# A change to a kernel

A Trainium2 kernel in Tile. Each change is traced through the code before it is run; then its result is given, and at the end why.

## The inputs

From the reference program:

~~~python
D_MODEL = 1024
BATCH = 1
SEQ = 256
DEPTH = 2
PLE_DIM = 256
BLOCK_Q = 128
DIFF_HEADS = 4
DIFF_DK = 64
DIFF_DV = 2 * DIFF_DK
RET_HEADS = 4
RET_DK = 64
RET_DV = 128
RET_CHUNK = 128
FOX_HEADS = 16
FOX_DH = D_MODEL // FOX_HEADS
REL_BUCKETS = 32
REL_MAX_DIST = 128
N_GROUPS = 4
EXPERTS_PER_GROUP = 4
N_EXPERTS = N_GROUPS * EXPERTS_PER_GROUP
TOP_K = 2
D_FF_EXPERT = D_MODEL // 2
DEEPNORM_ALPHA = (2 * DEPTH) ** 0.25
DEEPNORM_BETA = (8 * DEPTH) ** -0.25
LN_EPS = 1e-5
ROPE_BASE = 10000.0
A_QK = DIFF_HEADS * 2 * DIFF_DK
A_V = DIFF_HEADS * DIFF_DV
B_QK = RET_HEADS * RET_DK
B_V = RET_HEADS * RET_DV
EVEN_IN = 2 * A_QK + A_V + 2 * B_QK + 2 * B_V
EVEN_OUT = A_V + B_V
ODD_IN = 3 * FOX_HEADS * FOX_DH + FOX_HEADS
kernel_name = "hybrid_diffattn_retnet_fox_groupmoe"
~~~

The reference program's inputs, by name, type and shape:

~~~text
x: float32 [1, 256, 1024]
p: float32 [2, 1, 256, 256]
rel_bias: float32 [32, 4]
router_w: float32 [1024, 16]
even_w_in: float32 [1, 1024, 3072]
even_w_out: float32 [1, 1024, 1024]
even_lambda: float32 [1, 4, 64]
even_diff_norm: float32 [1, 128]
even_ret_norm: float32 [1, 128]
odd_w_in: float32 [1, 1024, 3088]
odd_b_forget: float32 [1, 16]
odd_w_out: float32 [1, 1024, 1024]
ln_mix_g: float32 [2, 1024]
ln_mix_b: float32 [2, 1024]
ln_ffn_g: float32 [2, 1024]
ln_ffn_b: float32 [2, 1024]
moe_w_gate: float32 [2, 16, 1024, 512]
moe_w_up: float32 [2, 16, 1024, 512]
moe_w_down: float32 [2, 16, 512, 1024]
ple_proj: float32 [2, 256, 1024]
ple_gate: float32 [2, 1024, 1024]
~~~

## The kernel

This version passes the check below. Parts that the changes do not touch are left out, as marked.

~~~python
import math
from contextlib import ExitStack
import numpy as np
import concourse.bass as bass
import concourse.tile as tile
from concourse import mybir
from concourse._compat import with_exitstack
F32 = mybir.dt.float32
FR = mybir.dt.float32r
BF = mybir.dt.bfloat16
F16 = mybir.dt.float16
I32 = mybir.dt.int32
U32 = mybir.dt.uint32
AF = mybir.ActivationFunctionType
OP = mybir.AluOpType
AX = mybir.AxisListType
XSLOT = (0, 1, 4), (3, 0, 4)
D = 1024
S = 256
FF = 512
NE = 16
CAP = 64
ALPHA = 4.0 ** 0.25
EPS = 1e-5
UP = 1024.0
LAM_INIT = 0.8 - 0.6 * math.exp(-0.3 * 0)
NEG = -1e30
DEPTH = 2
NBUF = 18
# ... lines 30 to 36 stand in the diff
EARLY = [("pg", DEPTH - 1, 0, 0), ("pg", DEPTH - 1, 0, 1), ("pg", DEPTH - 1, 1, 0)]
def moe_steps(l):
    def down(p, fh=(0, 1)):
        return [("d", l, e, h) for h in fh for e in UNITS[p]]
# ... lines 41 to 49 stand in the diff
    for fh in range(2):
        out += down(LAST, (fh,))
        if l == DEPTH - 1 and fh == 0:
            out += EARLY
    out.append(("pp", l, 1))
    i = out.index(("u", l, 2, 1))
    return out[:i] + out[i + 2:i + 8] + out[i:i + 2] + out[i + 8:]
def plan():
    out = []
    for l in range(DEPTH):
        if l == 0:
            cols = [0, 512, 1536, 1024, 2048, 2560]
            out += [("ein", c, kh) for c in cols for kh in range(2)]
        else:
            def qk(g):
                return [("oqk", g, kh) for kh in range(2)]
            def v(h):
                return [("ov", h, kh) for kh in range(2)]
            out += qk(0) + v(0) + qk(1) + v(1) + qk(2) + qk(3)
        out += [("wo", l, kh, nh) for kh in range(2) for nh in range(2)]
        out += moe_steps(l)
        out += [k for k in [("pg", l, nh, kh) for nh in range(2) for kh in range(2)] if k not in EARLY]
    return out
PLAN = plan()
NCHUNK = len(PLAN)
def stored():
    moe = [(n, l, e, h) for l in range(DEPTH) for e in range(NE) for n in "gud" for h in range(2)]
    return moe + [k for k in PLAN if k not in set(moe)]
STORED = stored()
AT = {k: i for i, k in enumerate(STORED)}
PLACE = {}
for _l in range(DEPTH):
    _i = PLAN.index(("g", _l, 0, 0))
    for _j, _p in PLACES.items():
        if (_l, _j) != (DEPTH - 1, 79):
            PLACE[_i + _j] = _p
def piece(inp, key):
    n = key[0]
    def kn(w, k0, c0, nk=4, nc=512):
        return w[k0 * 128:(k0 + nk) * 128, c0:c0 + nc].reshape(nk, 128, nc).transpose(1, 0, 2)
    if n == "ein":
        a = kn(inp["even_w_in"][0], 4 * key[2], key[1])
    elif n == "oqk":
        w = inp["odd_w_in"][0]
        g, kh = key[1:]
        a = np.concatenate([kn(w, 4 * kh, 256 * g, nc=256), kn(w, 4 * kh, 1024 + 256 * g, nc=256)], axis=2)
    elif n == "ov":
        a = kn(inp["odd_w_in"][0], 4 * key[2], 2048 + 512 * key[1])
    elif n == "wo":
        w = inp["even_w_out"][0] if key[1] == 0 else inp["odd_w_out"][0]
        a = kn(w, 4 * key[2], 512 * key[3])
    elif n in "gu":
        a = kn(inp["moe_w_gate" if n == "g" else "moe_w_up"][key[1], key[2]], 4 * key[3], 0)
    elif n == "d":
        a = kn(inp["moe_w_down"][key[1], key[2]], 2 * key[3], 0, nk=2, nc=1024)
    elif n == "pp":
        a = np.concatenate([kn(inp["ple_proj"][key[1]], 0, 512 * key[2], nk=2)] * 2, axis=1)
    else:
        a = kn(inp["ple_gate"][key[1]], 4 * key[3], 512 * key[2])
# ... lines 109 to 136 left out
    c[:, C_R:C_R + 96] = (r[:, None] % 32) == (np.arange(96)[None] % 32)
    inv = (10000.0 ** (-np.arange(32, dtype=np.float32) / 32)).astype(np.float32)
    ang = np.arange(256, dtype=np.float32)[:, None] * inv[None]
    cos, sin = np.cos(ang), np.sin(ang)
    ct = np.concatenate([cos, cos], 1).reshape(2, 128, 64)
    st = np.concatenate([-sin, sin], 1).reshape(2, 128, 64)
    c[:, C_CT:C_CT + 128] = ct.transpose(1, 0, 2).reshape(128, 128)
    c[:, C_ST:C_ST + 128] = st.transpose(1, 0, 2).reshape(128, 128)
    e = np.zeros((33, 384), np.float32)
    b = t5_buckets()
    for m in range(384):
        dd = 255 - m
        if dd >= 0:
            e[b[dd], m] = 1
        else:
            e[32, m] = NEG
    lg = np.log1p(-np.exp2(-5.0 - np.arange(4, dtype=np.float64)))
    rel = np.arange(256)[None, :] - r[:, None]
    dt = np.where(rel[:, None, :] >= 0, np.exp(np.maximum(rel, 0)[:, None, :] * lg[None, :, None]), 0.0) * 0.125
    return c, e, dt.astype(np.float32).reshape(128, 1024)
P_MG, P_MB, P_FG, P_FB, P_DG, P_RG, P_BF, P_RW, P_WF, P_END = 0, 16, 32, 48, 64, 65, 66, 67, 323, 579
def params(inp):
    p = np.zeros((128, P_END), np.float32)
    def col(a):
        return a.reshape(2, 8, 128).transpose(2, 0, 1).reshape(128, 16)
    p[:, P_MG:P_MG + 16] = col(inp["ln_mix_g"])
    p[:, P_MB:P_MB + 16] = col(inp["ln_mix_b"])
    p[:, P_FG:P_FG + 16] = col(inp["ln_ffn_g"])
    p[:, P_FB:P_FB + 16] = col(inp["ln_ffn_b"])
    p[:, P_DG] = inp["even_diff_norm"][0]
    p[:, P_RG] = inp["even_ret_norm"][0]
    for i in range(3):
        p[32 * i:32 * i + 16, P_BF] = inp["odd_b_forget"][0]
    rw, wf = (p[:, a:a + 256].reshape(128, 8, 32) for a in (P_RW, P_WF))
    rw[:, :, :16] = inp["router_w"].reshape(8, 128, 16).transpose(1, 0, 2)
    wf[:, :, :16] = inp["odd_w_in"][0][:, 3072:].reshape(8, 128, 16).transpose(1, 0, 2)
    return p
@with_exitstack
def trunk(ctx: ExitStack, tc, w, xT_d, pT_d, prm_d, rows_d, rb_d, cst_d, e_d, dt_d, out):
    nc = tc.nc
    PE, ACT, DVE, POOL = nc.tensor, nc.scalar, nc.vector, nc.gpsimd
    const = ctx.enter_context(tc.tile_pool(name="const", bufs=1))
    big = ctx.enter_context(tc.tile_pool(name="big", bufs=1))
    wp = ctx.enter_context(tc.tile_pool(name="wp", bufs=NBUF * CUT))
    wsp = ctx.enter_context(tc.tile_pool(name="wsp", bufs=NSPL))
    small = ctx.enter_context(tc.tile_pool(name="small", bufs=2))
    psum = ctx.enter_context(tc.tile_pool(name="psum", bufs=4, space=bass.MemoryType.PSUM))
    dram = ctx.enter_context(tc.tile_pool(name="dram", bufs=1, space=bass.MemoryType.DRAM))
    def bank(tag, dt=F32):
        return psum.tile([128, 512], dt, name=tag, tag=tag)
    ahead = {}
    pos = [0]
    def room(n=4):
        return [wp.tile([128, 2048 // CUT], F32, name="wt", tag="wt") for _ in range(n * CUT // 4)]
    def quarters(t):
        return [x[:, j:j + 512] for x in t for j in range(0, x.shape[-1], 512)]
    ranked = {}
    def source(key, c):
# ... lines 195 to 200 stand in the diff
        for _ in range(n):
            i = pos[0]
            if i >= NCHUNK:
                return
            place = PLACE.get(i)
            if place == "split":
                t = [wsp.tile([128, 512], F32, name="wt", tag=g) for g in ("whi", "wlo") for _ in range(2)]
            elif place is None:
                t = room(2 if PLAN[i][0] == "pp" else 4)
            elif place == "late":
                t = [late[0].tile([128, 2048], F32, name="wt", tag="late")]
            else:
                t = [slot(XSLOT[PLAN[i][1]][place], "wt", shape=(128, 2048))]
            c = 0
            for part in t:
                n = part.shape[-1]
                m = 512 if PLAN[i][0] == "d" and PLAN[i][2] in UNITS[LAST] and PLAN[i][3] else n
                for j in range(0, n, m):
                    nc.sync.dma_start(out=part[:, j:j + m], in_=source(PLAN[i], slice(c + j, c + j + m)))
                c += n
            t = quarters(t)
            ahead[PLAN[i]] = t
            pos[0] += 1
    def take(key, drop=True):
        while key not in ahead:
            fetch()
        return ahead.pop(key) if drop else ahead[key]
    late = [None]
    stay = const.tile([128, C_END - C_STAY], F32, name="stay")
    prm = const.tile([128, P_END], F32, name="prm")
    def slot(i, name, dt=F32, shape=(128, 8, S)):
        return big.tile(list(shape), dt, name=name, tag=f"s{i}")
    tmp = slot(2, "tmp", shape=(128, 2048))
    lam_p = tmp[:, 1024:1280]
    em = tmp[0:33, 1280:1664]
    bt = tmp[0:4, 1664:2048]
    cst = tmp[:, 1280:2048]
    rb = const.tile([33, 4], F32, name="rb")
    scr = dram.tile([4, 384], F32, name="scr")
    sap = scr[:, :]
    brev = tmp[:, 0:1024].rearrange("p (h k) -> p h k", h=4)
    x0 = slot(4, "x0")
    for i in range(2):
        ahead[PLAN[i]] = quarters(room())
    pos[0] = 2
    for k in range(8):
        if k < 2 or k % 2 == 0:
            k2 = slice(k, k + (2 if k else 1) - k % 2)
            nc.sync.dma_start(out=x0[:, k2, :], in_=xT_d[:, k2, :])
        c = (k % 4) * 512
        nc.sync.dma_start(out=ahead[PLAN[k // 4]][k % 4], in_=w[AT[PLAN[k // 4]], :, c:c + 512])
    nc.sync.dma_start(out=rb, in_=rb_d)
    nc.sync.dma_start(out=em, in_=e_d)
    mhalf = const.tile([128, 8], F32, name="mhalf")
    DVE.memset(mhalf, -0.5)
    warm = const.tile([128, 1], F32, name="warm")
    def preload(after=None):
        with tc.issue_after(after.ins) if after else ExitStack():
# ... lines 259 to 270 left out
    def centred(l):
# ... lines 272 to 274 left out
        for i, p in enumerate((P_MG, P_MB)):
            DVE.tensor_tensor(gb[:, :, 16 * i:16 * i + 16], rw[:, :, 0:16],
                              prm[:, p + 8 * l:p + 8 * l + 8][:, :, None].to_broadcast([128, 8, 16]), op=OP.mult)
        DVE.tensor_reduce(sums, gb.rearrange("p k e -> p e k"), axis=AX.X, op=OP.add)
        o = bank("w")
        PE.matmul(o[:, 0:32], lhsT=ones, rhs=sums, start=True, stop=True)
        DVE.tensor_copy(rc, o[:, 16:32])
        DVE.scalar_tensor_tensor(rw[:, :, 16:32], o[:, None, 0:16].to_broadcast([128, 8, 16]), -1.0 / D,
# ... lines 283 to 285 left out
    def split(hi, lo, src, after=None, eng=None, first=None):
# ... lines 287 to 291 left out
    def part(key, j, *how):
        if (key, j) not in parted:
            if held and not how:
                how = held.pop(0)
            parted[key, j] = wsplit(take(key, drop=j == 3)[j], *how)
        return parted[key, j]
# ... lines 298 to 300 left out
    def early(keys, after):
        for key in keys:
            for j in range(4):
                t = wp.tile([128, 2048 // CUT], FR, name="wf", tag="wt")
                hi, lo = t[:, 0:512], t[:, 512:1024]
                after = split(hi, lo, take(key, drop=j == 3)[j], after[1], None, after[0])
                parted[key, j] = hi, lo
# ... lines 308 to 337 left out
    def layer_norm_T(acc, dst, g0, b0, two, n2=None, residual=None, parts=None, copies=None, parting=None):
        st = [small.tile([128, 2, 6], F32, name="lnst") for _ in range(2)]
        pw = []
        m2 = small.tile([128, 2, 2], F32, name="lnmv", bufs=1)
        v2, r2, nm = [small.tile([128, 2], F32, name=n, bufs=1) for n in ("lnve", "lnrs", "lnnm")]
        def bn(tt, nh):
            DVE.bn_stats(st[tt][:, nh, :], acc[tt][nh])
        def stats(tt):
# ... lines 346 to 348 left out
            i = DVE.tensor_scalar(v2[:, tt], m2[:, tt, 1], EPS / ALPHA ** 2, 1.0 if parts else UP ** -2, op0=OP.add,
# ... lines 350 to 358 left out
        def own(tt):
            return [two.tile([128, 512], F32, name="tok", tag=("a", "aT", "sT", "sT")[2 * tt + nh], bufs=1 + tt)
# ... lines 361 to 366 left out
        def transposed(src, j):
            pt = bank("w").rearrange("p (b t) -> p b t", b=4)
# ... lines 369 to 381 left out
        def turn_parts(tok):
            at = [(0, 0), (1, 0), (1, 1), (2, 0), (2, 1), (3, 0), (3, 1), (4, 0)]
            pts = [bank("w" if i < 4 else "acc").rearrange("p (b t) -> p b t", b=2) for i in range(5)]
# ... lines 385 to 435 left out
        z = [two.tile([128, 512], F32, name="tok", tag="sT") for _ in range(2)]
# ... lines 437 to 451 left out
        lt, _ = logits_T(rw, [dst], ((0, 128), (128, 256)))
# ... lines 453 to 475 left out
    def logits_T(w32, xs, tiles=((0, S),)):
        o = bank("w")
# ... lines 478 to 486 left out
    def even(x2, y2, acc):
        with ExitStack() as es:
            one = es.enter_context(tc.tile_pool(name="ev1", bufs=1))
            two = es.enter_context(tc.tile_pool(name="ev2", bufs=2))
# ... lines 491 to 493 left out
            def heads_T(dst, c0, scale):
                keys = [("ein", c0, kh) for kh in range(2)]
                bk = [bank("acc") for _ in range(2)]
# ... lines 497 to 501 left out
            pb = bank("w")
# ... lines 503 to 519 left out
            def a_scores(h):
                t = two.tile([128, 2, 384], F32, name="t")
                sb = [bank("w") for _ in range(2)]
# ... lines 523 to 538 left out
                ri = two.tile([128, 2, 2], F32, name="ri", bufs=4)
# ... lines 540 to 546 left out
                pt = bank("w")
# ... lines 548 to 553 left out
            def tok(c0, then={}):
                keys = [("ein", c0, kh) for kh in range(2)]
                bk = [bank("acc") for _ in range(2)]
# ... lines 557 to 573 left out
            for i in range(2):
                o = bank("w")
# ... lines 576 to 582 left out
            for tt in range(2):
# ... lines 584 to 586 left out
                DVE.tensor_tensor(rot[:, tt, :].rearrange("p (h d) -> p h d", d=64), q3,
                                  ctb[:, None, :].to_broadcast([128, 8, 64]), op=OP.mult)
                sw = rot[:, 2 + tt, :].rearrange("p (h d) -> p h d", d=64)
                for i in range(2):
                    DVE.tensor_tensor(sw[:, :, 32 * i:32 * i + 32], q3[:, :, 32 - 32 * i:64 - 32 * i],
                                      stb[:, None, 32 * i:32 * i + 32].to_broadcast([128, 8, 32]), op=OP.mult)
# ... lines 593 to 599 left out
            for i in range(2):
                pt = bank("w").rearrange("p (b t) -> p b t", b=2)
# ... lines 602 to 607 left out
            vb_sb, sg = vg[:, 0:2, :], vg[:, 2:4, :]
# ... lines 609 to 614 left out
            for b in range(2):
                sb = [bank("w") for _ in range(2)]
# ... lines 617 to 633 left out
            DVE.tensor_scalar(gs[:, 0:1], prm[:, P_DG:P_DG + 1], (1.0 - LAM_INIT) / ALPHA, None, op0=OP.mult)
            DVE.tensor_scalar(gs[:, 1:2], prm[:, P_RG:P_RG + 1], 1.0 / ALPHA, None, op0=OP.mult)
            def to_yT(src, k0, g, tt):
                pt = bank("w").rearrange("p (b t) -> p b t", b=4)
# ... lines 638 to 644 left out
            def a_val(tt):
                o = bank("w")
# ... lines 647 to 662 left out
                DVE.tensor_tensor(y.rearrange("p (h d) -> p h d", h=4), o.rearrange("p (h d) -> p h d", h=4),
                                  sc[:, :, None].to_broadcast([128, 4, 128]), op=OP.mult)
                return y
            yb = []
            def b_val(tt):
                o = bank("w")
# ... lines 669 to 691 left out
            for tt in range(2):
                ACT.activation(sg[:, tt, :], gb[tt], AF.Silu)
            x = whole(x2, (POOL, 0, 2), (POOL, 2, 4), (POOL, 4, 6), (POOL, 6, 8))
            for tt in range(2):
                DVE.tensor_tensor(yb[tt], yb[tt], sg[:, tt, :], op=OP.mult)
# ... lines 697 to 708 left out
    def out_proj(l, x, y2, acc, kh, nh, k0=0, k1=4):
        if not acc:
            for tt in range(2):
                acc.append([bank("acc") for _ in range(2)])
# ... lines 713 to 725 left out
    def odd(x2, x, y2, acc):
        with ExitStack() as es:
            one = es.enter_context(tc.tile_pool(name="od1", bufs=1))
            two = es.enter_context(tc.tile_pool(name="od2", bufs=2))
# ... lines 730 to 736 left out
            def forget():
                pz = bank("w")
                PE.matmul(pz[0:96, 0:256], lhsT=sumr, rhs=zt.pop(), start=True, stop=True)
                bf = prm[0:96, P_BF:P_BF + 1]
                az, mz = [two.tile([128, 384], F32, name="z", tag="p", bufs=4)[0:96, 0:256] for _ in range(2)]
# ... lines 742 to 748 left out
                part = two.tile([128, 384], BF, name="z", tag="p", bufs=4)[0:96, 0:256]
# ... lines 750 to 759 left out
            def values(vh):
                keys = [("ov", vh, kh) for kh in range(2)]
                bk = [bank("acc") for _ in range(2)]
# ... lines 763 to 766 left out
            def qk_proj(g, then={}):
                keys = [("oqk", g, kh) for kh in range(2)]
                bk = [bank("acc") for _ in range(2)]
# ... lines 770 to 775 left out
            def scores(g, b, q, k):
                sb = [bank("w") for _ in range(2)]
# ... lines 778 to 783 left out
                for i in range(2):
                    h = 4 * g + 2 * b + i
                    s = sb[i]
                    PE.matmul(s[:, 0:256], lhsT=sel[:, h:h + 1].to_broadcast([96, 128]), rhs=cum3, start=False, stop=True,
                              skip_group_check=True)
                    PE.matmul(s[:, 256:384], lhsT=sel[:, h:h + 1].to_broadcast([96, 128]), rhs=cum3[:, 0:128], start=False, stop=True,
                              skip_group_check=True)
                    nm = two.tile([128, 2], F32, name="nm", bufs=4)
                    p = two.tile([128, 384], F32, name="p", bufs=4)
# ... lines 793 to 795 left out
                    rs = two.tile([128, 2], F32, name="rs", bufs=4)
# ... lines 797 to 799 left out
                    ri = two.tile([128, 2], F32, name="ri", bufs=4)
# ... lines 801 to 805 left out
            def turn(ps):
                for i in range(2):
                    pt = bank("w")
# ... lines 809 to 816 left out
            def values_T(g, b, pT):
                o = bank("w")
# ... lines 819 to 826 left out
                ACT.activation(yh[:, blk, :], o[:, 0:256], AF.Copy, scale=1.0 / ALPHA)
                DVE.scalar_tensor_tensor(yl[:, blk, :], o[:, 0:256], 1.0 / ALPHA, yh[:, blk, :],
# ... lines 829 to 874 left out
    def router(l, lt, rstd, finish, keep, residual, two):
        lb = bank("w")
        lg = lb[:, 0:32].rearrange("p (t e) -> p t e", t=2)
        for tt in range(2):
            lm = PE.matmul(lg[:, tt, :], lhsT=lt[:, tt * 128:(tt + 1) * 128], rhs=sumr[:, 16 * tt:16 * tt + 16], start=True, stop=True)
        def new(shape, name, dt=F32):
            return small.tile([128] + shape, dt, name=name, bufs=1)
        lq = new([16], "r_lq")
        DVE.scalar_tensor_tensor(lq, lg[:, 1, :], rstd, rc, op0=OP.mult, op1=OP.add)
        nm = new([2], "r_nm")
        ex = new([2, 16], "r_e")
        rs = new([2], "r_rs")
        for tt, t in ((0, lg[:, 0, :]), (1, lq)):
            DVE.tensor_reduce(nm[:, tt:tt + 1], t, axis=AX.X, op=OP.max, negate=True)
            i = ACT.activation(ex[:, tt, :], t, AF.Exp, bias=nm[:, tt:tt + 1], accum_out=rs[:, tt:tt + 1])
        with tc.issue_after(lm.ins):
            residual(3, 8)
        rest = finish(i)
        residual(8, 12)
        e4 = ex.rearrange("p t (g a) -> p (t g) a", g=4)
        sm = new([8, 6], "r_sm")
        DVE.tensor_tensor(sm[:, :, 0:2], e4[:, :, 0:2], e4[:, :, 2:4], op=OP.add)
        DVE.tensor_tensor(sm[:, :, 2:4], e4[:, :, 0:4:2], e4[:, :, 1:4:2], op=OP.add)
        DVE.tensor_tensor(sm[:, :, 4:5], e4[:, :, 0:1], e4[:, :, 3:4], op=OP.add)
        DVE.tensor_tensor(sm[:, :, 5:6], e4[:, :, 1:2], e4[:, :, 2:3], op=OP.add)
        gs = new([2, 4], "r_gs")
        DVE.tensor_reduce(gs.rearrange("p t g -> p (t g)"), sm, axis=AX.X, op=OP.max)
        gm, g2 = new([2], "r_gm"), new([2], "r_g2")
        c4, o1 = new([2, 4], "r_c4"), new([2, 4], "r_o1")
        DVE.tensor_reduce(gm, gs, axis=AX.X, op=OP.max)
        for tt in range(2):
            DVE.scalar_tensor_tensor(c4[:, tt, :], gs[:, tt, :], gm[:, tt:tt + 1], w4, op0=OP.is_equal, op1=OP.mult)
        DVE.tensor_reduce(g2, c4, axis=AX.X, op=OP.max)
        DVE.tensor_tensor(o1, c4, g2[:, :, None].to_broadcast([128, 2, 4]), op=OP.subtract)
        pm = new([8, 4], "r_pm")
        DVE.scalar_tensor_tensor(pm, o1.rearrange("p t g -> p (t g)")[:, :, None].to_broadcast([128, 8, 4]), 2.0, e4,
                                 op0=OP.mult, op1=OP.add)
        pm2 = pm.rearrange("p (t g) a -> p t (g a)", t=2)
        m8, x8 = new([2, 8], "r_m8"), new([2, 8], "r_x8", U32)
        for tt in range(2):
            DVE.max(out=m8[:, tt, :], in_=pm2[:, tt, :])
        for tt in range(2):
            DVE.max_index(out=x8[:, tt, :], in_max=m8[:, tt, :], in_values=pm2[:, tt, :])
        eq = new([2, 2, 16], "r_eq")
        for tt in range(2):
            DVE.tensor_tensor(eq[:, tt], i16[:, None, :].to_broadcast([128, 2, 16]),
                              x8[:, tt, 0:2, None].to_broadcast([128, 2, 16]), op=OP.is_equal)
        M = keep.tile([128, 2, 16], BF, name="r_M")
        DVE.tensor_tensor(M, eq[:, :, 0, :], eq[:, :, 1, :], op=OP.add)
        pp = bank("w")
        pv = pp[:, 0:32].rearrange("p (t e) -> p t e", t=2)
        PE.matmul(pv[:, 0, :], lhsT=strictb, rhs=M[:, 0, :], start=True, stop=True)
        PE.matmul(pv[:, 1, :], lhsT=onesb, rhs=M[:, 0, :], start=True, stop=False)
        pm = PE.matmul(pv[:, 1, :], lhsT=strictb, rhs=M[:, 1, :], start=False, stop=True)
        with tc.issue_after(pm.ins):
            residual(12, 16)
        pos = keep.tile([128, 2, 16], F32, name="r_pos")
        DVE.scalar_tensor_tensor(pos, pv, 1.0, M, op0=OP.add, op1=OP.mult)
        cnt = pp[:, 32:48]
        for tt in range(2):
            PE.matmul(cnt, lhsT=onesb, rhs=M[:, tt, :], start=tt == 0, stop=tt == 1)
# ... lines 936 to 946 stand in the diff
                              in_[:, :, None, FIXED:].to_broadcast([128, 2, NS, NS]), op=OP.mult)
            DVE.tensor_reduce(out[:, :, FIXED:], prod, axis=AX.X, op=OP.add)
        def order(behind):
            with tc.issue_after(behind):
                DVE.tensor_copy(load, cnt)
                DVE.scalar_tensor_tensor(key[:, 0, 0:NS], load[:, FIXED:], 16.0, i16[:, 0:NS], op0=OP.mult, op1=OP.subtract)
# ... lines 953 to 964 stand in the diff
            DVE.reciprocal(ri, rs)
            pr = new([2, 2], "r_pr")
            DVE.tensor_tensor(pr, m8[:, :, 0:2], ri[:, :, None].to_broadcast([128, 2, 2]), op=OP.mult)
            gsum = new([2], "r_gsum")
            DVE.tensor_tensor(gsum, pr[:, :, 0], pr[:, :, 1], op=OP.add)
            DVE.reciprocal(gsum, gsum)
            DVE.tensor_tensor(pr, pr, gsum[:, :, None].to_broadcast([128, 2, 2]), op=OP.mult)
            e2 = eq.rearrange("p t j e -> p (t j) e")
            DVE.tensor_tensor(e2, e2, pr.rearrange("p t j -> p (t j)")[:, :, None].to_broadcast([128, 4, 16]), op=OP.mult)
            gate = keep.tile([128, 2, 16], F32, name="r_gate")
            DVE.tensor_tensor(gate, eq[:, :, 0, :], eq[:, :, 1, :], op=OP.add)
# ... lines 976 to 982 stand in the diff
            fm = small.tile([1, 16], F32, name="r_fm")
# ... lines 984 to 994 stand in the diff
            def gather(q):
                sl[q] = two.tile([128, 2, 8 * CAP], F16, name="sel", tag="a" if q else "aT", bufs=1)[:, :, 0:4 * CAP]
                xg[q] = slot(xs, "xg")
                return select(q, sl[q])
            def together(q):
                us = UNITS[2 * q:2 * q + 2]
                return [us[0] + us[1]] if len(us) == 2 and us[1] == (us[0][-1] + 1, us[0][-1] + 2) else us
            def select(q, sel):
                c = 0
                for es in together(q):
                    n, p = len(es), pos if q == 0 else spos
                    s = LIGHT if es in UNITS and n == 4 else CAP
                    for tt in range(2):
                        i = DVE.tensor_tensor(sel[:, tt, c:c + n * s].rearrange("p (e s) -> p e s", e=n),
                                              slots[:, None, 0:s].to_broadcast([128, n, s]),
                                              p[:, tt, es[0]:es[0] + n, None].to_broadcast([128, n, s]), op=OP.is_equal)
                    c += n * s
                return i
            def rows(q, kbs):
                xt, sel = xg[q], sl[q]
                n = 128 * len(UNITS[2 * q:2 * q + 2])
                os = {kb: bank("w").rearrange("p (b s) -> p b s", b=2)[:, :, 0:n] for kb in kbs}
                for tj in ((0, 1, 2), (3,)):
                    for kb, b, i in [(kb, b, i) for kb in kbs for b in range(2) for i in tj]:
                        tt, j, k = i // 2, i % 2, 2 * kb + b
                        PE.matmul(os[kb][:, b, :], lhsT=n2[j][:, tt, k * 128:(k + 1) * 128], rhs=sel[:, tt, 0:n],
                                  start=b == 0 and i == 0, stop=i == 3, skip_group_check=True)
                for kb in kbs:
                    o = os[kb]
                    for b in range(2):
                        k = 2 * kb + b
                        g, be = prm[:, g0 + k:g0 + k + 1], prm[:, b0 + k:b0 + k + 1]
                        if kb % 2:
                            DVE.tensor_scalar(xt[:, k, 0:n], o[:, b, :], g, be, op0=OP.mult, op1=OP.add)
# ... lines 1029 to 1048 stand in the diff
                sT[q] = st
                gg = two.tile([128, 2], F32, name="gg")
# ... lines 1051 to 1063 stand in the diff
                for n in ("g", "u"):
                    if n == "u" and between:
                        between()
                    ps[n] = o = bank("w")
                    ws = {}
                    for kh in range(2):
                        for i, e in enumerate(UNITS[p]):
                            ws[i, kh] = take((n, l, e, kh))
                    for k in range(8):
                        if n == "g" and k == 4 and amid:
                            amid()
                        for i in range(len(UNITS[p])):
                            m = 128 // len(UNITS[p])
                            c = (p % 2) * 128 + m * i
                            PE.matmul(o[m * i:m * i + m, :], lhsT=xg[p // 2][:, k, c:c + m],
                                      rhs=ws[i, k // 4][k % 4], start=k == 0, stop=k == 7)
                return ps
            def act(ps):
                a = two.tile([128, FF], F32, name="a", bufs=1)
                ACT.activation(a, ps["g"], AF.Silu)
                DVE.tensor_tensor(a, a, ps["u"], op=OP.mult)
                return a
            def act_T(p, a):
                pt = bank("w")
                for f in range(4):
                    PE.transpose(pt[:, f * 128:(f + 1) * 128], a[:, f * 128:(f + 1) * 128], ident)
                t = two.tile([128, 4, 128], F32, name="aT", bufs=1)
                DVE.tensor_copy(t.rearrange("p f s -> p (f s)"), pt)
                aT[p] = t
            def down(p):
                ws = {}
                for fh in range(2):
                    for i, e in enumerate(UNITS[p]):
                        ws[i, fh] = take(("d", l, e, fh))
                ob = [bank("w") for _ in range(2)]
                steps = [(f, nh, i) for f in range(4) for nh in range(2) for i in range(len(UNITS[p]))]
                m = 128 // len(UNITS[p])
                if p == LAST:
                    steps.sort(key=lambda s: (s[0] // 2, s[2]))
                for f, nh, i in steps:
                            PE.matmul(ob[nh][m * i:m * i + m, :], lhsT=aT[p][:, f, m * i:m * i + m],
                                      rhs=ws[i, f // 2][2 * (f % 2) + nh],
                                      start=f == 0, stop=f == 3)
                y2 = []
                gg = gsl[p // 2][:, p % 2:p % 2 + 1]
                for nh in range(2):
                    yh, yl = [wsp.tile([128, 512], FR, name=n, tag=n) for n in ("whi", "wlo")]
                    with ExitStack() as es:
                        if last:
                            for i in last:
                                es.enter_context(tc.issue_after(i.ins))
                        last[:] = (ACT.activation(yh, ob[nh], AF.Copy, scale=gg),
                                   DVE.scalar_tensor_tensor(yl, ob[nh], gg, yh, op0=OP.mult, op1=OP.subtract))
                    y2.append((yh, yl))
                return y2
            def scatter(p, y2):
                for nh in range(2):
                    for tt in range(2):
                        for i in range(2):
                            j = PE.matmul(acc[tt][nh], lhsT=sT[p // 2][:, p % 2, tt * 128:(tt + 1) * 128],
                                          rhs=y2[nh][i], start=False,
                                          stop=p == LAST and i == 1, skip_group_check=True)
# ... lines 1126 to 1134 stand in the diff
                for j in range(4):
                    o = bank("w").rearrange("p (b t) -> p b t", b=2)
                    hT.append(wsp.tile([128, 2, S], F32, name="ohT", tag="wlo"))
                    for b in range(2):
                        k = 2 * j + b
                        for tt in range(2):
                            for i in range(2):
                                PE.matmul(o[:, b, tt * 128:(tt + 1) * 128], lhsT=n2[i][:, tt, k * 128:(k + 1) * 128],
                                          rhs=id16, start=i == 0, stop=i == 1, skip_group_check=True)
                        ACT.activation(hT[j][:, b, :], o[:, b, :], AF.Identity, bias=prm[:, b0 + k:b0 + k + 1],
                                       scale=prm[:, g0 + k:g0 + k + 1])
                pieces = w[0:DEPTH * NE * 6].rearrange("(x j) p (k c) -> x j p k c", j=6, k=4)
                downs = w.rearrange("x p (r c) -> x p r c", r=4)
                with tc.For_i(0, 4 * NE) as it:
                    e, f = [nc.s_assert_within(v, 0, m, skip_runtime_bounds_check_because="of 64 steps, four to an expert")
                            for v, m in ((it >> 2, NE - 1), (it & 3, 3))]
                    gu = {}
                    for j in range(4):
                        gu[j] = wsp.tile([128, 4, 128], F32, name="ow", tag="whi")
                        nc.gpsimd.dma_start(out=gu[j], in_=pieces[bass.ds(e + l * NE, 1), j, :, :, bass.ds(f * 128, 128)])
                    oe = T([128, 2], F32, name="oe", tag="oe", bufs=1)
                    DVE.tensor_copy(oe, og[:, :, bass.ds(e, 1)])
                    ob = bank("w")
                    for tt in range(2):
                        PE.matmul(ob[:, tt * 128:(tt + 1) * 128], lhsT=oe[:, tt:tt + 1].to_broadcast([128, 128]), rhs=ident,
                                  start=tt == 0, stop=True, skip_group_check=True)
                    o = bank("w")
                    for i in range(2):
                        for k in range(8):
                            PE.matmul(o[:, i * S:(i + 1) * S], lhsT=gu[2 * i + k // 4][:, k % 4, :], rhs=hT[k // 2][:, k % 2, :],
                                      start=i == 0 and k == 0, stop=k == 7, skip_group_check=True)
                    at = T([128, S], F32, name="oa", tag="a", bufs=1)
                    ACT.activation(at, o[:, 0:S], AF.Silu)
                    DVE.tensor_tensor(at, at, o[:, S:2 * S], op=OP.mult)
                    DVE.tensor_tensor(at, at, ob[:, 0:S], op=OP.mult)
                    for nh in range(2):
                        wt = wsp.tile([128, 512], F32, name="ow", tag="whi")
                        nc.gpsimd.dma_start(out=wt, in_=downs[bass.ds((e + l * NE) * 6 + 4 + nc.s_assert_within(f >> 1, 0, 1, skip_runtime_bounds_check_because="of four"), 1), :, bass.ds(nc.s_assert_within((f & 1) * 2 + nh, 0, 3, skip_runtime_bounds_check_because="of four"), 1), :])
                        for tt in range(2):
                            PE.matmul(acc[tt][nh], lhsT=at[:, tt * 128:(tt + 1) * 128], rhs=wt, start=False, stop=False,
                                      skip_group_check=True)
            def pp(half, pT, ppT):
                wpp = take(("pp", l, half))
                out = []
                if l == DEPTH - 1:
                    for tt in range(2):
                        pb = bank("w")
                        for k in range(2):
                            PE.matmul(pb, lhsT=pT[:, k, tt * 128:(tt + 1) * 128], rhs=wpp[k], start=k == 0, stop=k == 1)
                        out.append((ppT.rearrange("p (t h q) s -> p t h (q s)", t=2, h=2)[:, tt, half, :], pb))
                    return out
                for kb in (2 * half, 2 * half + 1):
                    pb = bank("w").rearrange("p (b t) -> p b t", b=2)
                    for b in range(2):
                        for k in range(2):
                            c = (2 * kb + b) % 4 * 128
                            PE.matmul(pb[:, b, :], lhsT=wpp[k][:, c:c + 128], rhs=pT[:, k, :],
                                      start=k == 0, stop=k == 1, skip_group_check=True)
                    out.append((ppT[:, 2 * kb:2 * kb + 2, :], pb))
                return out
            def broadcast():
                gb = slot(XSLOT[l][0], "gb", shape=(128, 2, 2, 512))
                for j, p in enumerate((P_FG, P_FB)):
                    for nh in range(2):
                        o = bank("w")
                        for b in range(4):
                            c = p + 8 * l + 4 * nh + b
                            PE.transpose(o[:, b * 128:(b + 1) * 128], prm[:, c:c + 1].to_broadcast([128, 128]), ident)
# ... lines 1203 to 1209 left out
            for p in range(len(UNITS)):
# ... lines 1211 to 1214 left out
                if p:
                    y2 = down(p - 1)
# ... lines 1217 to 1224 left out
                if p == 4:
                    fetch(11)
                    rv = nc.values_load(fi, min_val=0, max_val=1)
# ... lines 1228 to 1233 left out
                if p == PPAT:
                    pT = slot(XSLOT[l][1], "pT", shape=(128, 2, S))
                    nc.gpsimd.dma_start(out=pT, in_=pT_d[l])
                    ppT = keep.tile([128, 8, S], F32, name="ppT", tag="late")
                    for o in pp(0, pT, ppT):
                        DVE.tensor_scalar(*o, 0.5, None, op0=OP.mult)
            with tc.issue_after(scatter(LAST, down(LAST)).ins):
                return ppT, pp(1, pT, ppT), gb
    def ple(l, h2T, h22, ppT):
        x2 = slot(3, "xh", FR), slot(0, "xl", FR)
        x0 = Blocks(room())
        def gates(nh):
            keys = [("pg", l, nh, kh) for kh in range(2)]
            gb = [bank("acc") for _ in range(2)]
# ... lines 1248 to 1256 left out
        for nh, key in ((0, ("pg", l, 1, 0)), (1, ("oqk", 0, 0))):
            gb = gates(nh)
            prepare([key])
# ... lines 1260 to 1262 left out
    def ple_out(l, toks, after, h22, pp, gb):
        fetch(4)
        h, xs = [[t for _ in range(2) for t in room(2)] for _ in range(2)]
# ... lines 1266 to 1276 left out
        def mix(g, tt, nh, c, eng=DVE):
# ... lines 1278 to 1284 left out
        for nh in range(2):
            keys = [("pg", l, nh, kh) for kh in range(2)]
            gs = [bank("w" if i > 1 else "acc")[:, 0:u[1].stop - u[1].start] for i, u in enumerate(units[nh])]
# ... lines 1288 to 1304 left out
    for l in range(DEPTH):
        acc, y2 = [], []
        (even if l == 0 else odd)(*((x2,) if l == 0 else (x2, x0)), y2, acc)
        with ExitStack() as es:
            keep = es.enter_context(tc.tile_pool(name=f"mk{l}", bufs=1))
            two = es.enter_context(tc.tile_pool(name=f"mo{l}", bufs=2))
            late[0] = keep
# ... lines 1312 to 1316 left out
            def residual(i0, i1):
                for i in range(i0, i1):
                    tt, k = i // 8, i % 8
                    if len(z2) == tt:
                        z2.append([bank("acc") for _ in range(2)])
# ... lines 1322 to 1326 left out
            ppT, copies, gb = moe(l, hT, n2, acc, keep, two, hs, residual, *lgt)
# ... lines 1328 to 1335 left out
def kernel(**inputs):
# ... lines 1337 to 1340 left out
    arrays = {
        "in_w_dram": np.stack([piece(inp, k) for k in STORED]),
        "in_xT_dram": inp["x"][0].T.reshape(8, 128, S).transpose(1, 0, 2),
# ... lines 1344 to 1359 left out
~~~

## The check

Each version is built for the chip and then run in the instruction-level simulator with its race detector on. The run must end, and the outputs must be finite and agree with the reference within bounds. A version can fail by a data race, a semaphore race, a deadlock, NaN or inf, wrong values, a read of memory that it has not written, or a refusal by the build. The simulator fills memory that was never written with NaN and refuses most reads of bytes that still belong to an earlier tile. Tile gives a tile its slot at its first write; tiles of one tag take their slots in the order in which the code first writes them, while other ready work may be reordered; a deadlock over slots is found when the kernel is built.

## Change 1, to the kernel above

~~~diff
--- before.py
+++ after.py
@@ -30,7 +30,7 @@
 CUT = 2
 NSPL = 4
 PPAT = 5
-FIXED, LIGHT = 4, 32
+FIXED, LIGHT = 6, 32
 UNITS = [(0, 1), (2, 3), (4, 5), (6, 7), (8, 9), (12, 13, 14, 15), (10, 11)]
 LAST = len(UNITS) - 1
 PLACES = {20: "split", 21: "split", **{j + i: n for j in (14, 37, 58) for i, n in enumerate((0, 1, "late"))}, 79: 0, 22: 2}
@@ -41,9 +41,7 @@
     out = []
     for p in range(len(UNITS)):
         out += [(n, l, e, kh) for n in ("g", "u") for kh in range(2) for e in UNITS[p]]
-        if p == 1:
-            out += down(0) + down(1)
-        elif p > 2:
+        if p:
             out += down(p - 1)
         if p == PPAT:
             out.append(("pp", l, 0))
@@ -195,6 +193,8 @@
         if key[0] in ("g", "u", "d") and key[2] >= FIXED:
             l = key[1]
             of = w[(l * NE + FIXED) * 6:(l + 1) * NE * 6].rearrange("(x j) p c -> x j p c", j=6)
+            if callable(ranked[l]):
+                ranked[l] = ranked[l]()
             return of[bass.ds(ranked[l][key[2] - FIXED], 1), "gud".index(key[0]) * 2 + key[3], :, c]
         return w[AT[key], :, c]
     def fetch(n=1):
@@ -936,11 +936,11 @@
         NS = NE - FIXED
         tmp = two.tile([128, 512], F32, name="r_tmp", tag="a", bufs=1)
         key = tmp[:, 0:32].rearrange("p (i e) -> p i e", i=2)
-        perm = tmp[:, 32:176].rearrange("p (r e) -> p r e", r=NS)
-        prod = tmp[:, 176:464].rearrange("p (t r e) -> p t r e", t=2, r=NS)
+        perm = tmp[:, 32:32 + NS * NS].rearrange("p (r e) -> p r e", r=NS)
+        prod = tmp[:, 176:176 + 2 * NS * NS].rearrange("p (t r e) -> p t r e", t=2, r=NS)
         load = tmp[:, 464:480]
         far = tmp[:, 480:496].rearrange("p (i r) -> p i r", i=2)
-        rank = tmp[:, 496:512].bitcast(U32).rearrange("p (i r) -> p i r", i=2)
+        rank = keep.tile([128, 16], U32, name="r_rank")
         spos = keep.tile([128, 2, 16], F32, name="r_spos")
         def arranged(out, in_):
             DVE.tensor_tensor(prod, perm[:, None].to_broadcast([128, 2, NS, NS]),
@@ -953,12 +953,12 @@
             DVE.tensor_scalar(key[:, 1, 0:NS], key[:, 0, 0:NS], -1.0, None, op0=OP.mult)
             for i in range(2):
                 DVE.max(out=far[:, i, :], in_=key[:, i, 0:NS])
-                DVE.max_index(out=rank[:, i, :], in_max=far[:, i, :], in_values=key[:, i, 0:NS])
-            _, ranked[l] = nc.values_load_multi_w_load_instructions(
-                rank[0:1].rearrange("p i r -> p (i r)")[:, 0:NS], engines=[mybir.EngineType.SP], min_val=0, max_val=NS - 1,
-                skip_runtime_bounds_check_because="indices of the largest of so many")
+                DVE.max_index(out=rank[:, i * (NS - 4):i * (NS - 4) + 8], in_max=far[:, i, :], in_values=key[:, i, 0:NS])
+            ranked[l] = lambda: nc.values_load_multi_w_load_instructions(
+                rank[0:1, 0:NS], engines=[mybir.EngineType.SP], min_val=0, max_val=NS - 1,
+                skip_runtime_bounds_check_because="indices of the largest of so many")[1]
             DVE.tensor_tensor(perm, i16[:, None, 0:NS].to_broadcast([128, NS, NS]),
-                              rank.rearrange("p i r -> p (i r)")[:, 0:NS, None].to_broadcast([128, NS, NS]), op=OP.is_equal)
+                              rank[:, 0:NS, None].to_broadcast([128, NS, NS]), op=OP.is_equal)
             arranged(spos, pos)
         def later():
             ri = new([2], "r_ri")
@@ -976,7 +976,7 @@
             sgate = keep.tile([128, 2, 16], F32, name="r_sgate")
             DVE.tensor_copy(sgate[:, :, 0:FIXED], gate[:, :, 0:FIXED])
             arranged(sgate, gate)
-            cap = keep.tile([128, 16], F32, name="r_cap")
+            cap = tmp[:, 496:512]
             DVE.memset(cap, float(CAP))
             DVE.tensor_scalar(cap[:, FIXED:], key[:, 1, 0:NS], far[:, 1, 3:4], None, op0=OP.is_ge)
             DVE.tensor_scalar(cap[:, FIXED:], cap[:, FIXED:], float(LIGHT - CAP), float(CAP), op0=OP.mult, op1=OP.add)
@@ -984,11 +984,14 @@
             DVE.tensor_tensor(fm, load[0:1], cap[0:1], op=OP.is_gt)
             fi = keep.tile([1, 1], I32, name="r_fi")
             DVE.tensor_reduce(fi, fm, axis=AX.X, op=OP.max)
-            return gate, sgate, cap, fi
+            beyond = prod.rearrange("p t r e -> p (t r e)")[:, 0:32].rearrange("p (t e) -> p t e", t=2)
+            DVE.tensor_tensor(beyond, pos, cap[:, None, :].to_broadcast([128, 2, 16]), op=OP.is_gt)
+            DVE.scalar_tensor_tensor(gate, beyond, 1.0 / ALPHA, gate, op0=OP.mult, op1=OP.mult)
+            return gate, sgate, fi
         return pos, spos, order, later, rest
     def moe(l, hT, n2, acc, keep, two, xs, residual, *lt):
             pos, spos, order, later, rest = router(l, *lt, keep, residual, two)
-            gate = sgate = cap = fi = None
+            og = sgate = fi = None
             g0, b0 = P_MG + 8 * l, P_MB + 8 * l
             xg, sl, aT, sT, gsl = {}, {}, {}, {}, {}
             last = []
@@ -1029,20 +1032,20 @@
                         else:
                             ACT.activation(xt[:, k, 0:n], o[:, b, :], AF.Identity, bias=be, scale=g)
             def back(q, after=None):
-                nonlocal gate, sgate, cap, fi
+                nonlocal og, sgate, fi
                 if q == 0:
                     with tc.issue_after(after):
-                        gate, sgate, cap, fi = later()
+                        og, sgate, fi = later()
                 s32 = two.tile([128, 2, 4 * CAP], F32, name="sel", tag="a", bufs=1)
                 select(q, s32)
                 o = bank("w").rearrange("p (b t) -> p b t", b=2)
-                og = bank("w")
+                sg = bank("w")
                 us = UNITS[2 * q:2 * q + 2]
                 for b in range(len(us)):
                     for tt in range(2):
                         c = slice(b * 128, (b + 1) * 128)
                         PE.transpose(o[:, b, tt * 128:(tt + 1) * 128], s32[:, tt, c], ident)
-                        PE.matmul(og[:, 16 * b:16 * b + 16], lhsT=s32[:, tt, c], rhs=sgate[:, tt, :],
+                        PE.matmul(sg[:, 16 * b:16 * b + 16], lhsT=s32[:, tt, c], rhs=sgate[:, tt, :],
                                   start=tt == 0, stop=tt == 1, skip_group_check=True)
                 st = two.tile([128, 2, 256], FR, name="sT")
                 DVE.tensor_copy(st[:, 0:len(us)], o[:, 0:len(us)])
@@ -1051,13 +1054,13 @@
                 if len(together(q)) < len(us):
                     for i in range(2):
                         r, c = slice(64 * i, 64 * i + 64), us[0][i]
-                        DVE.tensor_scalar(gg[r], og[r, c:c + 19:18], 1.0 / ALPHA, None, op0=OP.mult)
+                        DVE.tensor_scalar(gg[r], sg[r, c:c + 19:18], 1.0 / ALPHA, None, op0=OP.mult)
                 else:
                     for b, es in enumerate(us):
                         n = 128 // len(es)
                         for i, e in enumerate(es):
                             r = slice(n * i, n * i + n)
-                            DVE.tensor_scalar(gg[r, b:b + 1], og[r, 16 * b + e:16 * b + e + 1], 1.0 / ALPHA, None, op0=OP.mult)
+                            DVE.tensor_scalar(gg[r, b:b + 1], sg[r, 16 * b + e:16 * b + e + 1], 1.0 / ALPHA, None, op0=OP.mult)
                 gsl[q] = gg
             def gate_up(p, between, amid=None):
                 ps = {}
@@ -1126,9 +1129,6 @@
                 return j
             def overflow():
                 T = two.tile
-                og = T([128, 2, 16], F32, name="og", tag="og", bufs=1)
-                DVE.tensor_tensor(og, pos, cap[:, None, :].to_broadcast([128, 2, 16]), op=OP.is_gt)
-                DVE.scalar_tensor_tensor(og, og, 1.0 / ALPHA, gate, op0=OP.mult, op1=OP.mult)
                 id16 = T([128, 128], F16, name="id16", tag="id16", bufs=1)
                 DVE.tensor_copy(id16, ident)
                 hT = []
~~~

### Trace

1. Hunks in order.
 - `FIXED, LIGHT = 6, 32`: NS becomes 10; `UNITS` is unchanged.
 - `moe_steps`: `down(p - 1)` now follows every unit p > 0 instead of two downs after p == 1.
 - `source`: `ranked[l]` may be a callable, called at the first ranked fetch.
 - `router` views: `perm` at columns 32:132 of `tmp`, `prod` at 176:376, and `rank` becomes a `keep` tile [128,16].
 - `order`: second `max_index` writes `rank[:, 6:14]`; register loads become a lambda; `rank[:, 0:NS]` feeds `perm`.
 - `later`: `cap` moves to `tmp[:, 496:512]`; `beyond` reuses `prod`; `gate` is scaled in place.
 - `moe`/`back`: names become `og`, `sgate`, `fi`; the PSUM bank becomes `sg`.
 - `overflow`: the SBUF tile `og` and its two instructions go.

2. Plan order. Relative to ("g", l, 0, 0), units 0 and 1 take 0..15, then d0 takes 16..19, unit 2 20..27, d1 28..31, unit 3 32..39. `out.index(("u", l, 2, 1))` is 14, and the move puts 16..21 at 14..19. So d0 stands at 14..17, the kh 0 gate pieces of experts 4 and 5 at 18 and 19, and u2, u3 kh=1 at 20 and 21. Do the two "split" places still carry the same keys? Yes, 20 and 21 are u2 and u3 as before. Before the change, units 2 and 3 ended at 40 as well, so entries from 32 on are unchanged, and place 37 keeps its key. Consumption is now nearer to fetch order: unit 1 forces fetches through 21, `down(0)` finds 14..17, then unit 2. Place 22 (slot s4) now holds g4 kh=1, whose release comes with unit 2. The calls around the loop (1211 to 1224) are left out, so other s4 tenants are not followed. Nothing printed forms a slot cycle.

3. Lazy load. Is the lambda set before use? The first key with expert >= 6 is at 32, later than the old first ranked key at 24, while `order` stands where it stood. The registers are read from `rank`, now in `keep` (bufs=1, one tile), so a later "a" tile cannot take the bytes. `of` covers 10 experts and the bounds are 0..9. The index `key[2] - FIXED` runs 0..9 against ten values. This closes.

4. Ranking. i=0 writes `rank[:, 0:8]`, the heaviest in order; i=1 writes 6:14, overwriting 6 and 7 with the lightest two and going on upward. Columns 0:10 are then six heaviest and four lightest, which for ten distinct keys (`load*16 - i16`) is a permutation. Positions 12..15 equal FIXED+6..FIXED+9, the four lightest, matching the `LIGHT` unit (12,13,14,15). Both writes are on one engine to one tile, and Tile's tracking orders the overlap. The maximum takes 10 inputs. Shapes of `perm` [128,10,10] and `prod` [128,2,10,10] match `in_[:, :, None, FIXED:]`, ten columns.

5. Scratch lifetimes. `tmp` has tag "a", bufs=1. It was already read in `later` through `key`, `far`, `load` and `prod`, so `cap` and `beyond` lengthen its life only to the end of `later`, before `s32` with the same tag in `back`. Columns: prod ends at 376, load 464:480, far 480:496, cap 496:512, no overlap. `beyond` overwrites `prod[0:32]` after `arranged(sgate, gate)` has reduced it; `cap` is memset first. Operands are SBUF float32 on the vector engine. `keep` loses `r_cap`, gains `r_rank`, both 64 bytes.

6. Gate in place. Does anyone want the unscaled gate afterwards? `sgate` has been copied from it before, in program order, and `back` uses `sgate` only. `overflow` reads `og[:, :, bass.ds(e, 1)]`, which is now the scaled gate with the excess mask: the same product as the removed pair. Renaming the bank `sg` keeps `back` from overwriting the nonlocal `og`. Sound.

7. Who writes `spos`? The tile is `keep.tile([128, 2, 16], F32, name="r_spos")`. Its printed writer is `arranged(spos, pos)`, which ends in `DVE.tensor_reduce(out[:, :, FIXED:], prod, ...)`: columns 6..15 now, 4..15 before. The fixed head of `sgate` gets `DVE.tensor_copy(sgate[:, :, 0:FIXED], gate[:, :, 0:FIXED])`, but lines 936 to 964 contain no such copy for `spos`.

8. Who reads it? `p = pos if q == 0 else spos` in `select`. Trip q=0: `together(0)` gives (0,1,2,3), read from `pos`, fully written. Trip q=1: UNITS[2:4] is [(4,5),(6,7)], and (6,7) equals (5+1,5+2), so one group (4,5,6,7), n=4. The read is `p[:, tt, 4:8]` of `spos` for tt = 0 and 1. Columns 4 and 5 have no writer; 6 and 7 do. With FIXED=4 the bound of q == 0 coincided with FIXED, which is what had covered them. Trip q=2: (8,9) and (12..15) are not consecutive, so two groups, all columns above 6. Trip q=3: (10,11), written.

9. Could another line fill columns 4:6? The router lines from `NS = NE - FIXED` to its return are all printed between the listing and the diff, and `moe` up to `select` is printed too. The left-out loop lines 1211 to 1233 are unseen; no printed line suggests a `spos` write there, and under FIXED = 4 nothing needed one. The read is reached twice, from `gather(1)` through `select(q, sl[q])` and from `back(1)` through `select(q, s32)`, in both layers, on every input.

10. What would the value do? `is_equal` against NaN or stale bytes would give no match or an arbitrary one, so experts 4 and 5 would lose their tokens even if the read were tolerated. The check names the read itself as a failure, and it comes before any wrong sum.

11. Weighing. Plan, ranking, lazy registers, scratch aliasing and gate scaling hold on the printed lines. The certain fault is the read of `spos[:, tt, 4:6]`, never written, first met when q=1 is selected; wrong values are the fallback if the stale bytes are accepted. The forecast is a refused read of unwritten memory.

Verdict before the run: it reads memory that it has not written, or goes out of bounds (chance of passing: 4 in 100).

### Result

The version read memory that it had not written, or went out of bounds.

~~~text
RuntimeError: Attempt to read data for sbuf tensor r_spos_1489 (id: 266) accessed memory that's potentially conflicting with
  - dt_125 (line 491, id: 22)
~~~

## Trying a fix

Steps 7 and 8 found it: `r_spos_1489` is the tile `spos`, whose columns 4 and 5 stay unwritten. The bytes under them are still charged to `dt_125`, the earlier tile from line 491, which is left out. The repair must give `spos` its fixed head.

~~~diff
--- before.py
+++ after.py
@@ -960,4 +960,5 @@
             DVE.tensor_tensor(perm, i16[:, None, 0:NS].to_broadcast([128, NS, NS]),
                               rank[:, 0:NS, None].to_broadcast([128, NS, NS]), op=OP.is_equal)
+            DVE.tensor_copy(spos[:, :, 0:FIXED], pos[:, :, 0:FIXED])
             arranged(spos, pos)
         def later():
~~~

The copy writes columns 0:6 and `arranged` writes 6:16, so every column that `select` reads has a writer, and experts 4 and 5 keep their own positions. It adds one vector instruction per layer, no tile and no space. What remains is a fault that the first one hid: the new place of key 22 in s4, the late register load, or the scratch views. Those held on the printed lines, so a pass is likely. Chance of passing: 87 in 100.

The patched version passed the check.

The run confirms the missing head of `spos`; the patched version was not run on a chip. The copy cures the fault by giving columns 4 and 5 their positions from `pos`, and gives up no part of the change. Copying `4:FIXED` would do on the printed lines, where `select` reads columns 0 to 3 from `pos`. The copy is the only line that differs between the failed version and the passing one; the passing run does not prove the change's hunks one by one.

## Why change 1 failed

The check refuses most reads of bytes that still belong to an earlier tile. Every column that such a checked read names therefore needs a writer. Before the change `FIXED` was 4, so the written part of `spos` began at the first expert of q = 1.

The result on a chip would be harmed by the code's own logic: leftover bytes would be compared with slot numbers, and rows of experts 4 and 5 chosen by them. Not run.

The trace in hindsight. Steps 7 and 8 decide the case, and they hold. Step 2 left the other tenants of the slot behind place 22 open, and step 9 rested on unseen loop lines for any other writer of `spos`; the calls that start `gather` and `back` are left out too. The message bears out the missing write. The patched version, with only the copy added, passes, so no second fault in the plan order, the late register loads or the shared scratch showed in the simulator. Step 10's numeric effect was not run.

To carry over. When a constant that marks where a table's written part begins is raised, list every reader's first column against it, and look for a second bound, here `q == 0`, that agreed with the old value only by coincidence.
